# A change to a kernel

A Trainium2 kernel in raw Bass. Each change is traced through the code before it is run; then its result is given, and at the end why.

## The inputs

From the reference program:

~~~python
D_MODEL = 1024
BATCH = 1
SEQ = 512
DEPTH = 2
DEC_BATCH = 8
DEC_SEQ = 8
PAST_LEN = 2048
PAGE_SIZE = 128
N_A = DEPTH // 2
N_B = DEPTH - N_A
MEM_W = D_MODEL // 4
H_MEM = 4
MEM_HD = MEM_W // H_MEM
N_MEM = 256
RET_HD = 128
H_RET = (D_MODEL - MEM_W) // RET_HD
RET_W = H_RET * RET_HD
RET_CHUNK = 128
V_HD = 128
H_MLA = (D_MODEL - MEM_W) // V_HD
MLA_W = H_MLA * V_HD
Q_LORA = 384
KV_LORA = 256
NOPE = 128
ROPE = 64
Q_BLOCK = 128
D_FF = 4 * D_MODEL
ROPE_BASE = 10000.0
EPS = 1e-6
kernel_name = 'yoco_retention_mla_memory_decoder_step'
F32 = jnp.float32
~~~

The reference program's inputs, by name, type and shape:

~~~text
x_prompt: float32 [1, 512, 1024]
x_sample: float32 [8, 8, 1024]
mem_prompt: float32 [1, 256, 1024]
state_ret: float32 [1, 8, 6, 128, 128]
cache_mla: float32 [160, 128, 320]
cache_mem_k: float32 [2, 8, 256, 4, 64]
cache_mem_v: float32 [2, 8, 256, 4, 64]
page_table: int32 [8, 16]
a_norm1: float32 [1, 1024]
a_w_in: float32 [1, 1024, 3328]
a_w_out: float32 [1, 1024, 1024]
b_norm1: float32 [1, 1024]
b_w_in: float32 [1, 1024, 640]
b_q_norm: float32 [1, 384]
b_w_qb: float32 [1, 384, 1152]
b_w_out: float32 [1, 1024, 1024]
kv_norm: float32 [1024]
w_dkv: float32 [1024, 320]
kv_a_norm: float32 [256]
w_uk: float32 [6, 256, 128]
w_uv: float32 [6, 256, 128]
mem_norm: float32 [2, 1024]
w_mem_k: float32 [2, 1024, 256]
w_mem_v: float32 [2, 1024, 256]
mlp_norm: float32 [2, 1024]
w_up: float32 [2, 1024, 4096]
w_down: float32 [2, 4096, 1024]
final_norm: float32 [1024]
~~~

## The kernel

This version passes the check below. Parts that the changes do not touch are left out, as marked.

~~~python
from contextlib import ExitStack
import numpy as np
import concourse.bass as bass
from concourse import mybir
F32 = mybir.dt.float32
F32R = mybir.dt.float32r
I32 = mybir.dt.int32
ALU = mybir.AluOpType
ACT = mybir.ActivationFunctionType
AX = mybir.AxisListType.X
P = 128
D = 1024
KD = D // P
SEQ, NB, TS = 512, 8, 8
NS = NB * TS
ROWS = SEQ + NS
HALF = ROWS // 2
RT = SEQ // P
# ... lines 19 to 21 left out
H_MLA, Q_LORA, KV, NOPE, ROPE = 6, 384, 256, 128, 64
CKR = KV + ROPE
D_FF = 4096
PAST, PAGE = 2048, 128
NPAGES = PAST // PAGE
EPS = 1e-6
MLA_SCALE = float(NOPE + ROPE) ** -0.5
MEM_SCALE = float(MEM_HD) ** -0.5
# ... lines 30 to 38 left out
SLOT = [0] + [(1, 2, 3, 0, 4)[(n - 1) % 5] for n in range(1, CHUNKS)]
Z_SIDES = {3: 0, 5: 1, 7: 2, 8: 3}
GROUP = 8
NGROUP = D_FF // (GROUP * P)
# ... lines 43 to 47 left out
M_MLP = [0, 0]
# ... lines 49 to 55 left out
M_END = M_MLP[1] + 2 * GROUP * NGROUP
NRAW = 4
NSPLIT = 2
LAP = 2 * GROUP
G_A1, G_MEM, G_MLP, G_KVN, G_B1, G_FIN, G_BQ, G_KVA = 0, 8, 24, 40, 48, 56, 64, 67
N_GAIN = 69
# ... lines 62 to 64 left out
A_RES = BASE
A_XH = A_RES + ACTS
A_XL = A_XH + ACTS
A_MH = A_XL + ACTS
A_ML = A_MH + ACTS
# ... lines 70 to 74 left out
A_IDENT = A_MROW + DEPTH * 2 * 512 * 4
A_ONES = A_IDENT + 512
A_GAIN = A_ONES + 512
A_VEC = A_GAIN + 288
A_RSTD = A_VEC + 256
A_SS = A_RSTD + TILE
A_SQ = A_SS + TILE
# ... lines 82 to 88 left out
        self.sem, self.n, self.lap, self.i, self.at = sem, 0, 0, None, 0
# ... lines 90 to 100 left out
def build(nc, t, o):
    with ExitStack() as ctx:
# ... lines 103 to 106 left out
        def sem(name):
            return ctx.enter_context(nc.semaphore(name))
        res = sb("res", [P, KD, ROWS], F32, A_RES)
        xh = sb("xh", [P, KD, ROWS], F32R, A_XH)
        xl = sb("xl", [P, KD, ROWS], F32R, A_XL)
        mh = sb("mh", [P, KD, ROWS], F32R, A_MH)
        ml = sb("ml", [P, KD, ROWS], F32R, A_ML)
# ... lines 114 to 118 left out
        ident = sb("ident", [P, P], F32, A_IDENT)
        ones = sb("ones", [P, P], F32, A_ONES)
        gain = sb("gain", [P, N_GAIN], F32, A_GAIN)
        rstd = sb("rstd", [P, ROWS], F32, A_RSTD)
        ss = sb("ss", [P, ROWS], F32, A_SS)
        sq = sb("sq", [P, ROWS], F32, A_SQ)
# ... lines 125 to 217 left out
        ytmp = sb("ytmp", [P, KD, ROWS], F32, A_XH)
        yrow = [sb(f"yrow{n}", [P, D], F32, A_MH + n * D * 4) for n in range(RT + 1)]
        vec = sb("vec", [P, 64], F32, A_VEC)
        ps = ctx.enter_context(nc.psum_tensor("ps", [P, 8, 512], F32))
        def acc(m, n=HALF):
# ... lines 223 to 227 left out
        acc_ready, acc_free = sem("acc_ready"), sem("acc_free")
# ... lines 229 to 232 left out
        sq_ready, sq_used = sem("sq_ready"), sem("sq_used")
        h_hi, h_lo = sem("h_hi"), sem("h_lo")
        ss_ps, std_ready = sem("ss_ps"), sem("std_ready")
        mem_hi, mem_lo = sem("mem_hi"), sem("mem_lo")
        kv_rows_ps, kv_rows = sem("kv_rows_ps"), sem("kv_rows")
        out_dma, y_out = sem("out_dma"), sem("y_out")
# ... lines 239 to 248 left out
        r_rows, r_act, r_dve, r_kv, r_os, r_state, r_o, r_osb = (
            sem(f"r_{n}") for n in ("rows", "act", "dve", "kv", "os", "state", "o", "osb"))
        r_cent, r_sq, r_var, r_std, r_mix, r_hi, r_lo = (
            sem(f"r_{n}") for n in ("cent", "sq", "var", "std", "mix", "hi", "lo"))
# ... lines 253 to 255 left out
        c_tr, c_row = sem("c_tr"), sem("c_row")
        qa_hi, qa_lo, qr_ready = sem("qa_hi"), sem("qa_lo"), sem("qr_ready")
        kv_ps, kv_act, kv_dve = sem("kv_ps"), sem("kv_act"), sem("kv_dve")
        ab_ps, l_q = sem("ab_ps"), sem("l_q")
        u_sc, u_max, u_exp, u_norm, u_tr, u_pt, u_pv, u_hi, u_lo = (
            sem(f"u_{n}") for n in ("sc", "max", "exp", "norm", "tr", "pt", "pv", "hi", "lo"))
        pg_in = [[sem(f"pg_in{n}_{bb}") for bb in range(2)] for n in range(5)]
        uv_in, uvs_in, table_in = sem("uv_in"), sem("uvs_in"), sem("table_in")
        l_tr, l_keys_act, l_keys_dve, l_new, l_probs, l_back, l_sc, l_max, l_exp, l_alpha, l_pv, l_o, l_fin = (
# ... lines 265 to 270 stand in the diff
            return 5 * (n // 4) + 1 + n % 4
        t_order = []
        for n in range(CHUNKS + 2):
            if n < CHUNKS:
                t_order += [("keys", n, u) for u in range(3)]
            if n % 4 == 1 and n < CHUNKS:
                t_order.append(("new", n // 4, 0))
            if n < CHUNKS:
                t_order += [("keys", n, u) for u in (3, 4)]
# ... lines 280 to 285 left out
        def t_done(what):
            kind, n, u = what
            if kind == "keys":
                return (l_keys_dve, n + 1) if u == 3 else (l_keys_act, 4 * n + min(u, 3) + 1)
            return {"new": l_new, "probs": l_probs, "back": l_back}[kind], n + 1
# ... lines 291 to 295 left out
        def _(sp):
            def load(m, src, i=None, k=KD):
                if m >= NRAW or i is not None:
                    sp.wait_ge(wlo_ready, at(m - NRAW + 1, i))
                sp.dma_start(raw[:, m % NRAW, 0:k, :], src).then_inc(w_loaded[m % NRAW], 16)
            sp.dma_start(ident[:, :], t["c_ident"]).then_inc(mem_in, 16)
            for n in range(2):
                sp.dma_start(memrow[:, n, :], t["mem_prompt"][0, P * n:P * n + P, :]).then_inc(mem_in, 16)
# ... lines 304 to 310 left out
            for h in range(H_RET):
                for part in range(4):
                    load(M_Z + 2 + 4 * h + part, wcols(wa, RET_W * part + P * h))
            def out_and_mlp(layer, w_out):
                for j in range(KD):
                    load(M_OUT[layer] + j, wcols(w_out, P * j))
                m0 = M_MLP[layer]
                up, down = t["w_up"][layer], t["w_down"][layer]
                with sp.Fori(0, NGROUP) as i:
                    for j in range(GROUP):
                        load(m0 + j, up[:, bass.ds(i * (GROUP * P) + j * P, P)].rearrange("(k p) n -> p k n", p=P), i)
                    for j in range(KD):
                        load(m0 + GROUP + j, down[bass.ds(i * (GROUP * P), GROUP * P), P * j:P * j + P].rearrange("(k p) n -> p k n", p=P), i)
# ... lines 324 to 327 left out
            sp.wait_ge(wlo_ready, m - NRAW + 1)
            kr_w = t["w_dkv"][:, KV:CKR].rearrange("(k p) n -> p k n", p=P)
            for n in range(2):
                sp.dma_start(raw[:, m % NRAW, :, 64 * n:64 * n + 64], kr_w).then_inc(w_loaded[m % NRAW], 16)
            for j in range(5):
                load(M_BIN + j, wcols(t["b_w_in"][0], P * j))
            sp.wait_ge(acc_ready, M_KV + 3)
            sp.dma_start(table[:, :], t["page_table"].rearrange("(a b) n -> a (b n)", a=1)).then_inc(table_in, 16)
            sp.wait_ge(table_in, 16)
            def load_pages(n):
                for bb in range(2):
                    for g in range(4):
                        e = (2 * (n // 4) + bb) * NPAGES + 4 * (n % 4) + g
                        page = sp.value_load(table[0:1, e:e + 1], min_val=0, max_val=t["cache_mla"].shape[0] - 1)
                        sp.dma_start(pages[SLOT[n]][bb][:, g, :],
# ... lines 343 to 347 left out
            for j in range(H_MLA // 2):
                m = M_QB + H_MLA + j
                sp.wait_ge(wlo_ready, m - NRAW + 1)
                for n in range(2):
                    c = (NOPE + ROPE) * (2 * j + n) + NOPE
                    sp.dma_start(raw[:, m % NRAW, 0:3, 64 * n:64 * n + 64],
                                 wq[:, c:c + 64].rearrange("(k p) n -> p k n", p=P)).then_inc(w_loaded[m % NRAW], 16)
            sp.wait_ge(acc_ready, M_OUT[1])
            sp.wait_ge(wlo_ready, M_OUT[1])
            for n in range(1, CHUNKS):
                before = [x for x in range(n) if SLOT[x] == SLOT[n]]
                if before:
                    sp.wait_ge(l_pv, chunk_step(before[-1]) + 1)
                elif SLOT[n] == 4:
                    sp.wait_ge(out_dma, 16 * (2 * DEPTH + 2))
                    sp.wait_ge(u_sc, MEM_UNITS)
                load_pages(n)
            sp.wait_ge(l_pv, chunk_step(12) + 1)
# ... lines 366 to 375 stand in the diff
        for m in range(M_END):
            total[m % NRAW] += 32 if m in double else 16
            loaded_value[m] = total[m % NRAW]
        def k_tiles(m):
            return 3 if M_QB <= m < M_OUT[1] else KD
        @block.gpsimd
        def _(pool):
            def put(dst, src):
                pool.dma_start(dst, src).then_inc(out_dma, 16)
                n_out[0] += 1
            pool.dma_start(gain[:, :], t["gains"]).then_inc(gain_in, 16)
            pool.dma_start(ones[:, :], t["c_ones"]).then_inc(gain_in, 16)
            pool.wait_ge(xT_ready, 4)
            for dst, name in ((ropeC, "c_ropeC"), (ropeS, "c_ropeS"),
# ... lines 390 to 392 left out
                d = dst[:, :] if len(dst.shape) == 2 else dst[:, :, :]
# ... lines 394 to 412 left out
            for m in range(KD):
                pool.wait_ge(x_hi, m + 1)
                pool.tensor_scalar(t1[:, :], res[:, m, :], gain[:, G_A1 + m:G_A1 + m + 1], None, ALU.mult).then_inc(pool_own, 1)
# ... lines 416 to 435 left out
            for dst, name in ((ropeCb, "c_ropeCb"), (ropeSb, "c_ropeSb"), (diag, "c_diag"), (newmask, "c_newmask")):
                d = dst[:, :] if len(dst.shape) == 2 else dst[:, :, :]
# ... lines 438 to 447 left out
        def _(pe):
            mm = pe.matmul
            def dense(m, hi, lo, n=HALF, i=None, ready=None, k=None, part=None, half=None):
                k = k or k_tiles(m)
                part = part or range(k)
                if 0 in part and half != 1:
                    pe.wait_ge(wlo_ready, at(m + 1, i))
                    if m >= 2 or i is not None:
                        pe.wait_ge(acc_free, at(m - 1, i))
                s = m % NSPLIT
                cols = ((0, 0),) if n != HALF else ((0, 0), (1, HALF)) if half is None else ((half, HALF * half),)
                for kk in part:
                    if ready is not None:
                        pe.wait_ge(ready[0], ready[1](kk))
                    for nth, (w, x) in enumerate(((wh, hi), (wh, lo), (wl, hi))):
# ... lines 463 to 470 stand in the diff
                pe.wait_ge(sq_used, squares)
                for c in range(2):
                    last = mm(ps[:, 4 + c, 0:HALF], ones[:, :], ss[:, HALF * c:HALF * c + HALF], start=True, stop=True)
                last.then_inc(ss_ps, 1)
            pe.wait_ge(mem_in, 16 * 3)
            for n in range(4 + KD + 1):
                b = n % 8
                if n == 4:
                    pe.wait_ge(x_in, 16 * (RT + 1))
                if n >= 8:
                    pe.wait_ge(xT_taken, n - 7)
                if n < 4:
                    for kk in range(2):
                        for r in range(2):
                            last = pe.transpose(ps[:, b, 256 * kk + P * r:256 * kk + P * r + P],
                                                memrow[:, r, P * (2 * n + kk):P * (2 * n + kk) + P], ident[:, :])
                elif n < 4 + KD:
                    for r in range(RT):
                        last = pe.transpose(ps[:, b, P * r:P * r + P], xrow[:, r, P * (n - 4):P * (n - 4) + P], ident[:, :])
                else:
                    for kk in range(KD):
                        last = pe.transpose(ps[:, b, NS * kk:NS * kk + NS], xsrow[:, P * kk:P * kk + P], ident[0:NS, 0:NS])
# ... lines 493 to 495 left out
            pe.wait_ge(sq_used, KD)
            mm(ps[:, 4, 0:NMEM], ones[:, :], ss[:, 0:NMEM], start=True, stop=True).then_inc(ss_ps, 1)
            for layer in range(DEPTH):
                for j in range(4):
                    dense(M_MEM + 4 * layer + j, lambda kk, col, n: mh[:, kk, NMEM * layer:NMEM * layer + n],
                          lambda kk, col, n: ml[:, kk, NMEM * layer:NMEM * layer + n], n=NMEM,
                          ready=(mem_lo, lambda kk: 8 * layer + kk + 1))
            def kv_to_rows(m):
# ... lines 504 to 506 left out
                for r in range(2):
                    last = pe.transpose(ps[:, 6 + m % 2, P * r:P * r + P], src[:, P * r:P * r + P], ident[:, :])
                last.then_inc(kv_rows_ps, 1)
            stats(2 * KD)
            for j in range(2):
                dense(M_Z + j, tiles(xh), tiles(xl), ready=(x_lo, lambda kk: kk + 1) if j == 0 else None)
                for m in range(4 * j, 4 * j + 4):
                    kv_to_rows(m)
            def mem_step(layer, k):
                mb, u0 = mem[layer], MEM_UNITS * layer
                if k == 0:
                    pe.wait_ge(acc_free, M_OUT[layer])
# ... lines 519 to 624 left out
            def ret_rows(h):
                zq, zk, zv = (z[:, h % 2, x, :] for x in range(3))
                pe.wait_ge(acc_free, M_Z + 2 + 4 * h + 3)
# ... lines 628 to 663 left out
            def ret_sums(h):
                pe.wait_ge(r_sq, h + 1)
                for n in range(RT + 1):
                    rows = P if n < RT else NS
                    last = mm(ps[0:rows, 4, n:n + 64], ss[:, P * n:P * n + rows], ones[:, 0:64], start=True, stop=True)
                last.then_inc(r_var, 1)
            def ret_norm(h):
                pe.wait_ge(r_diag, h + 1)
                for c in range(2):
                    last = mm(ps[:, (4, 7)[c], P:P + HALF], ones[:, :], sq[:, HALF * c:HALF * c + HALF], start=True, stop=True)
                last.then_inc(r_inv, 1)
            def z_tile(h, part, middle=None):
                for ks in (range(KD // 2), range(KD // 2, KD)):
                    dense(M_Z + 2 + 4 * h + part, tiles(xh), tiles(xl), part=ks)
# ... lines 678 to 680 left out
            for h in range(1, H_RET):
                for part, (middle, end) in enumerate(((None, ret_rows), (None, ret_kv), (ret_out, ret_cent), (ret_sums, ret_norm))):
                    z_tile(h, part, middle)
                    if (h, part) == (H_RET - 1, 3):
# ... lines 685 to 692 left out
            def out_and_mlp(layer):
                if layer == 0:
                    pe.wait_ge(me_lo, RT)
                    pe.wait_ge(ms_lo, 2)
                    for part in (range(H_RET - 1), range(H_RET - 1, KD)):
                        for j in range(2):
                            dense(M_OUT[0] + j, tiles(mh), tiles(ml), ready=(r_lo, lambda kk: min(kk + 1, H_RET)), part=part)
                else:
                    pe.wait_ge(uv_lo, 1)
                    for j in range(2):
                        dense(M_OUT[1] + j, tiles(mh), tiles(ml), half=1)
                for j in range(2, KD):
                    dense(M_OUT[layer] + j, tiles(mh), tiles(ml))
                x0 = (8, 24)[layer]
                stats((24, 45)[layer])
                m0, h0 = M_MLP[layer], GROUP * NGROUP * layer
                def group(i, base):
# ... lines 710 to 718 stand in the diff
            stats(32)
            for j in range(3):
                dense(M_KV + j, tiles(xh), tiles(xl), ready=(x_lo, lambda kk: 16 + kk + 1) if j == 0 else None)
            stats(34)
            for j in range(5):
                dense(M_BIN + j, tiles(mh), tiles(ml), ready=(mem_lo, lambda kk: 16 + kk + 1) if j == 0 else None)
            pe.wait_ge(std_ready, 5)
            stats(37)
            def qb_tile(n):
                if n < M_OUT[1] - M_QB:
                    dense(M_QB + n, tiles(xh), tiles(xl), ready=(qa_lo, lambda kk: kk + 1) if n == 0 else None)
            mem_samples(1, qb_tile)
            def turn(n):
# ... lines 732 to 737 left out
                if n <= RT:
                    rows = P if n < RT else NS
                    for c in range(2):
                        pe.transpose(ps[0:rows, bank, P * c:P * c + P], cT[:, c, P * n:P * n + rows], ident[:, :])
                    pe.transpose(ps[0:rows, bank, 2 * P:2 * P + 64], krz[0:64, 0, P * n:P * n + rows], ident[0:64, 0:64]).then_inc(c_tr, 1)
                elif n < TURNS:
                    if n == RT + 1:
                        pe.wait_ge(uk_in, 32)
                    for c in range(2):
                        last = pe.transpose(ps[:, bank, P * c:P * c + P], uk[:, c, n - RT - 1, :], ident[:, :])
                    last.then_inc(uk_tr, 1)
            pe.wait_ge(acc_free, M_OUT[1])
# ... lines 750 to 752 left out
            def key_or_value(e):
                if e >= 4:
                    pe.wait_ge((kv_act, kv_dve)[e % 2], (e - 4) // 2 + 1)
                for c in range(2):
                    if e < H_MLA:
                        last = mm(ps[:, e % 4, 0:SEQ], uk[:, c, e, :], cT[:, c, 0:SEQ], start=(c == 0), stop=(c == 1))
                    else:
                        r, half = (e - H_MLA) // 2, (e - H_MLA) % 2
                        last = mm(ps[:, e % 4, 0:3 * P], cT[:, c, P * r:P * r + P],
                                  uv[:, c, 3 * half:3 * half + 3, :].rearrange("p h v -> p (h v)"), start=(c == 0), stop=(c == 1))
# ... lines 763 to 772 left out
            pe.wait_ge(kv_act, ITEMS // 2)
            pe.wait_ge(kv_dve, ITEMS // 2)
            def unit_scores(q):
                if not 0 <= q < UNITS:
                    return
                if q >= 2:
                    pe.wait_ge(u_exp, q - 1)
# ... lines 780 to 790 left out
            def unit_turn(q):
# ... lines 792 to 794 left out
                if q:
                    pe.wait_ge(u_pt, q)
# ... lines 797 to 805 left out
            def unit_values(q):
                if not 0 <= q < UNITS:
                    return
                pe.wait_ge(u_pt, q + 1)
# ... lines 810 to 823 left out
            def turned(kind, n, u=0):
# ... lines 825 to 830 left out
                if kind == "keys":
                    if u in (0, 2):
                        pe.wait_ge(pg_in[SLOT[n]][u // 2], 64 * SLOT[:n + 1].count(SLOT[n]))
                    for g in range(4):
                        bb, k, two = (4 * u + g) // 10, (4 * u + g) % 10 // 2, g % 2
                        rows = pages[SLOT[n]][bb][:, 2 * two:2 * two + 2, :].rearrange("p g n -> p (g n)")
                        last = pe.transpose(ps[:, bank, P * g:P * g + P], rows[:, P * k:P * k + P], ident[:, :])
                elif kind == "probs":
                    s = chunk_step(n)
                    pe.wait_ge(l_exp, s + 1)
                    for g in range(4):
                        last = pe.transpose(ps[:, bank, P * g:P * g + P], sE[:, s % 2, P * g:P * g + P], ident[:, :])
                elif kind == "new":
                    pe.wait_ge(l_exp, 5 * n + 1)
                    last = pe.transpose(ps[0:NEW, bank, 0:P], sE[:, n % 2, 0:NEW], ident[:, :])
                else:
                    pe.wait_ge(l_fin, n + 1)
# ... lines 848 to 850 left out
            def new_scores(n):
# ... lines 852 to 855 left out
                if s:
                    pe.wait_ge(l_exp, s)
# ... lines 858 to 862 left out
            def page_scores(n):
# ... lines 864 to 867 left out
                pe.wait_ge(l_exp, s)
                pe.wait_ge(l_keys_act, 4 * n + 4)
                pe.wait_ge(l_keys_dve, n + 1)
# ... lines 871 to 878 left out
            def new_values(n):
# ... lines 880 to 882 left out
                pe.wait_ge(l_new, pair + 1)
                if s:
                    pe.wait_ge(l_o, s)
# ... lines 886 to 889 left out
            def page_values(n):
# ... lines 891 to 893 left out
                pe.wait_ge(l_probs, n + 1)
                pe.wait_ge(l_o, s)
                for g in range(4):
                    for bb in range(2):
                        last = mm(ps[64 * bb:64 * bb + 64, 7, 0:KV], sPT[:, s % 2, g, 64 * bb:64 * bb + 64], pages[SLOT[n]][bb][:, g, 0:KV],
# ... lines 899 to 922 left out
            pe.wait_ge(ms_lo, 4)
            dense(M_OUT[1], tiles(mh), tiles(ml), half=0)
            turned("back", PAIRS - 1)
            dense(M_OUT[1] + 1, tiles(mh), tiles(ml), half=0)
            pe.wait_ge(uvs_in, 32)
            pe.wait_ge(l_back, PAIRS)
            pe.wait_ge(l_exp, 5 * PAIRS)
            for h in range(H_MLA):
                for c in range(2):
# ... lines 932 to 952 stand in the diff
            def do(ins, count=own):
                ins.then_inc(count.sem, 1)
                count.n += 1
# ... lines 956 to 962 stand in the diff
                if m >= 2 or i is not None:
                    act.wait_ge(acc_ready, at(m - 1, i))
                k = k_tiles(m)
                do(f(wh[:, m % 2, 0:k, :], raw[:, m % NRAW, 0:k, :], ACT.Copy), C[whi_ready])
            def squares(src, n=ROWS):
                if C[sq_ready].n:
                    act.wait_ge(sq_used, C[sq_ready].n)
                do(f(sq[:, 0:n], src, ACT.Square), C[sq_ready])
            def root(nth, width, out, n=HALF):
                act.wait_ge(ss_ps, nth)
                if n == HALF:
                    do(f(halves(out), ps[:, 4:6, 0:HALF], ACT.Sqrt, bias=EPS, scale=1.0 / width), C[std_ready])
                else:
                    do(f(out, ps[:, 4, 0:n], ACT.Sqrt, bias=EPS, scale=1.0 / width), C[std_ready])
            def head(dst, src, g, count):
                do(f(dst, src, ACT.Copy, scale=gain[:, g:g + 1]), count)
# ... lines 979 to 982 left out
            for kk in range(KD):
                act.wait_ge(xT_taken, kk // 2 + 1)
                squares(memT[:, kk, :], NMEM)
                head(mh[:, kk, 0:NMEM], memT[:, kk, :], G_MEM + kk, C[mem_hi])
            w_head(0)
            root(1, D, rstd[:, 0:NMEM], NMEM)
            for kk in range(KD):
                head(mh[:, kk, NMEM:2 * NMEM], memT[:, kk, :], G_MEM + KD + kk, C[mem_hi])
            act.wait_ge(xT_taken, 4 + KD + 1)
            for m in range(M_MEM, M_Z):
                w_head(m + 1)
                squares(res[:, m, :])
                head(xh[:, m, :], res[:, m, :], G_A1 + m, C[x_hi])
            root(2, D, rstd[:, :])
            for j in range(2):
                w_head(M_Z + j + 1)
                for m in range(4 * j, 4 * j + 4):
                    act.wait_ge(kv_rows_ps, m + 1)
                    col = MEM_W * (m % 4 // 2) + P * (m % 2)
                    do(f(mrow[:, m // 4, :, col:col + P], ps[:, 6 + m % 2, 0:2 * P].rearrange("p (r d) -> p r d", r=2), ACT.Copy), C[kv_rows])
            def mem_step(layer, k):
                mb, u0 = mem[layer], 2 * RT * layer
                if k < 2 * RT:
# ... lines 1006 to 1009 left out
                    for b in range(2):
                        do(f(mb["E"][:, k % 2, b, :], ps[:, k % 2, 256 * b:256 * b + 256], ACT.Exp,
                             bias=vec[:, v + 4 + b:v + 5 + b], scale=MEM_SCALE, accum_out=vec[:, v + 8 + b:v + 9 + b]),
# ... lines 1013 to 1023 left out
            def mem_samples(layer, side):
# ... lines 1025 to 1032 left out
                def heads(G):
                    g = G % 2
                    act.wait_ge(ms_otr, G + 1)
                    for a in range(2):
                        for j in range(2):
                            src = ps[64 * a:64 * a + 64, 7, P * j:P * j + P].rearrange("p (b h t) -> p b h t", b=4, h=H_MEM)[:, :, 2 * j + a, :]
                            dst = mh[64 * a:64 * a + 64, 6 + j, SEQ + 32 * g:SEQ + 32 * g + 32].rearrange("p (b t) -> p b t", b=4)
# ... lines 1040 to 1068 left out
            def ret_sums(h):
                act.wait_ge(r_var, h + 1)
                do(f(vec[:, 40:40 + RT], ps[:, 4, 0:RT], ACT.Sqrt, bias=EPS, scale=1.0 / P))
                do(f(vec[0:NS, 40 + RT:41 + RT], ps[0:NS, 4, RT:RT + 1], ACT.Sqrt, bias=EPS, scale=1.0 / P), C[r_std])
            def ret_norm(h):
                act.wait_ge(r_mix, h + 1)
                do(f(mh[:, h, :], t1[:, :], ACT.Copy), C[r_hi])
            def z_tile(h, part, middle=None):
                m = M_Z + 2 + 4 * h + part
# ... lines 1078 to 1080 left out
                if part == 3:
                    act.wait_ge(acc_free, m + 1)
                    do(f(t2[:, :], t1[:, :], ACT.Tanh, scale=0.5), C[gate_tanh])
            mem_samples(0, lambda n: z_tile(0, Z_SIDES[n]) if n in Z_SIDES else None)
            for h in range(1, H_RET):
                for part, (middle, end) in enumerate(((None, ret_rows), (None, ret_kv), (ret_out, ret_cent), (ret_sums, ret_norm))):
                    z_tile(h, part, middle)
                    if (h, part) == (H_RET - 1, 3):
# ... lines 1089 to 1098 left out
            def out_and_mlp(layer, g_next):
                for j in range(KD):
                    if j:
                        w_head(M_OUT[layer] + j + 1)
                    act.wait_ge(acc_free, M_OUT[layer] + j + 1)
                    squares(res[:, j, :])
                    head(xh[:, j, :], res[:, j, :], G_MLP + 8 * layer + j, C[x_hi])
                root((3, 7)[layer], D, rstd[:, :])
                m0 = M_MLP[layer]
                def group(base, i=None):
                    last = i is None
                    for j in range(GROUP):
                        w_head(m0 + base + j + 1, i)
                        act.wait_ge(acc_free, at(m0 + base + j + 1, i))
                        do(f(t2[:, :], t1[:, :], ACT.Square))
                        do(f(mh[:, j, :], t2[:, :], ACT.Copy), C[h_hi])
                    for j in range(KD):
# ... lines 1116 to 1122 stand in the diff
                                head(xh[:, j, :], res[:, j, :], g_next + j, C[x_hi])
                            else:
                                do(f(ytmp[:, j, :], res[:, j, :], ACT.Copy, scale=gain[:, G_FIN + j:G_FIN + j + 1]), C[y_ready])
                with act.Fori(0, NGROUP - 1) as i:
                    for c, lap in ((own, GROUP), (C[whi_ready], LAP), (C[h_hi], GROUP)):
                        c.enter(i, lap)
                    group(0, i)
                for c in (own, C[whi_ready], C[h_hi]):
                    c.leave(NGROUP - 1)
                group(LAP * (NGROUP - 1))
            out_and_mlp(0, G_KVN)
            root(4, D, rstd[:, :])
            for m in range(M_KV, M_QB):
                w_head(m + 1)
                for kk in range(3 * (m - M_KV), min(3 * (m - M_KV) + 3, KD)):
                    head(mh[:, kk, :], res[:, kk, :], G_B1 + kk, C[mem_hi])
                act.wait_ge(acc_free, m + 1)
# ... lines 1140 to 1158 left out
            for e in range(0, ITEMS, 2):
                act.wait_ge(kv_ps, e + 1)
                if e < H_MLA:
                    do(f(kn[:, e, :], ps[:, e % 4, 0:SEQ], ACT.Copy), C[kv_act])
                else:
                    r, half = (e - H_MLA) // 2, (e - H_MLA) % 2
                    do(f(vrowB[:, r, 3 * P * half:3 * P * half + 3 * P], ps[:, e % 4, 0:3 * P], ACT.Copy), C[kv_act])
            def unit_exp(q):
# ... lines 1167 to 1172 left out
                if q < MEM_UNITS:
                    for b in range(2):
                        do(f(mE[:, q % 2, 256 * b:256 * b + 256], ps[:, q % 2, 256 * b:256 * b + 256], ACT.Exp,
                             bias=vec[:, v + 4 + b:v + 5 + b], scale=MEM_SCALE, accum_out=vec[:, v + 8 + b:v + 9 + b]),
# ... lines 1177 to 1199 left out
            def keys(n, u):
# ... lines 1201 to 1206 left out
                do(f(cTs[n % 2][:, 4 * u:4 * u + 4, :], ps[:, 4 + x % 2, :].rearrange("p (g k) -> p g k", g=4), ACT.Copy), C[l_keys_act])
            def new_probs(n):
# ... lines 1209 to 1214 left out
                do(f(sPT[0:NEW, s % 2, 0, :], ps[0:NEW, 4 + x % 2, 0:P], ACT.Copy), C[l_new])
            def sample_exp(s):
                act.wait_ge(l_max, s + 1)
                if s >= 2:
                    old = t_at["new", (s - 2) // 5, 0] if (s - 2) % 5 == 0 else t_at["probs", 4 * ((s - 2) // 5) + (s - 2) % 5 - 1, 0]
                    act.wait_ge(l_tr, old + 1)
                    act.wait_ge(l_o, s - 1)
                width = CHUNK if s % 5 else NEW
                do(f(sE[:, s % 2, 0:width], ps[:, 6, 0:width], ACT.Exp, bias=vec[:, 32 + s % 3:33 + s % 3], scale=MLA_SCALE,
                     accum_out=vec[:, 36 + s % 2:37 + s % 2]), C[l_exp])
                if s % 5:
                    do(f(vec[:, 38 + s % 2:39 + s % 2], vec[:, 32 + (s - 1) % 3:33 + (s - 1) % 3], ACT.Exp,
                         bias=vec[:, 32 + s % 3:33 + s % 3], scale=-1.0), C[l_alpha])
# ... lines 1228 to 1240 left out
                if 0 <= n < CHUNKS and n % 4 == 0:
                    sample_exp(5 * (n // 4))
                unit_exp(2 * n + 1)
                unit_exp(2 * (n + 1))
            unit_values(UNITS - 1)
            act.wait_ge(l_pv, chunk_step(13) + 1)
            w_head(M_OUT[1])
            w_head(M_OUT[1] + 1)
# ... lines 1249 to 1262 stand in the diff
            def do(ins, count=own):
                ins.then_inc(count.sem, 1)
                count.n += 1
                dve.wait_ge(count.sem, count.value())
# ... lines 1267 to 1273 stand in the diff
                dve.wait_ge(whi_ready, at(m + 1, i))
                k = k_tiles(m)
                do(tt(wl[:, m % 2, 0:k, :], raw[:, m % NRAW, 0:k, :], wh[:, m % 2, 0:k, :].bitcast(F32), ALU.subtract), C[wlo_ready])
            def tail(dst, src, g, hi, count):
                do(stt(dst, src, gain[:, g:g + 1], hi.bitcast(F32), ALU.mult, ALU.subtract), count)
            def add_squares(first, n=ROWS):
                dve.wait_ge(sq_ready, C[sq_used].n + 1)
                if first is None:
                    do(tt(ss[:, 0:n], ss[:, 0:n], sq[:, 0:n], ALU.add), C[sq_used])
                else:
                    if first:
                        dve.wait_ge(ss_ps, first)
                    do(copy(ss[:, 0:n], sq[:, 0:n]), C[sq_used])
            def invert(nth, out):
                dve.wait_ge(std_ready, nth)
                do(dve.reciprocal(out, out))
            def scaled(m, out, r):
                dve.wait_ge(acc_ready, m + 1)
                do(tt(halves(out), acc(m), halves(r), ALU.mult), C[acc_free])
# ... lines 1293 to 1295 left out
            def memory_tail(layer, kk):
                dve.wait_ge(mem_hi, KD * layer + kk + 1)
                c = NMEM * layer
                tail(ml[:, kk, c:c + NMEM], memT[:, kk, :], G_MEM + 8 * layer + kk, mh[:, kk, c:c + NMEM], C[mem_lo])
# ... lines 1300 to 1303 left out
            for n in range(4, 4 + KD + 1):
                dve.wait_ge(xT_ready, n + 1)
                if n < 4 + KD:
                    do(copy(res[:, n - 4, 0:SEQ], ps[:, n % 8, :]), C[xT_taken])
                else:
                    do(copy(res[:, :, SEQ:ROWS], ps[:, n % 8, :].rearrange("p (k r) -> p k r", k=KD)), C[xT_taken])
# ... lines 1310 to 1312 left out
            for m in range(M_MEM, M_Z):
# ... lines 1314 to 1317 left out
                dve.wait_ge(acc_ready, m + 1)
                dst = kT[:, m // 4, m % 2, :] if m % 4 < 2 else vT[:, 2 * (m // 4) + m % 2, :]
# ... lines 1320 to 1418 left out
            def ret_kv(h):
# ... lines 1420 to 1425 left out
                for half in range(2):
                    part = s0[:, 4 * half:4 * half + 4, :]
# ... lines 1428 to 1447 left out
            def z_tile(h, part, middle=None):
# ... lines 1449 to 1452 left out
                dst = z[:, h % 2, part, :]
                if part < 2:
                    dve.wait_ge(acc_ready, m + 1)
# ... lines 1456 to 1461 left out
                else:
                    scaled(m, t1[:, :], rstd[:, :])
                    dve.wait_ge(gate_tanh, h + 1)
                    do(stt(dst, t2[:, :], 1.0, t1[:, :], ALU.add, ALU.mult))
            do(dve.memset(sq[NS:P, SEQ:ROWS], 0.0))
# ... lines 1467 to 1469 left out
            for h in range(1, H_RET):
                for part, (middle, end) in enumerate(((None, ret_rows), (None, ret_kv), (ret_out, ret_cent), (ret_sums, ret_norm))):
                    z_tile(h, part, middle)
                    if (h, part) == (H_RET - 1, 3):
# ... lines 1474 to 1483 left out
            def add_residual(m, j, i=None):
                dve.wait_ge(acc_ready, at(m + 1, i))
                do(tt(halves(res[:, j, :]), halves(res[:, j, :]), acc(m), ALU.add), C[acc_free])
            def out_and_mlp(layer, g_next):
                for j in range(KD):
# ... lines 1489 to 1493 left out
                    tail(xl[:, j, :], res[:, j, :], G_MLP + 8 * layer + j, xh[:, j, :], C[x_lo])
                invert((3, 7)[layer], rstd[:, :])
                m0, h0 = M_MLP[layer], GROUP * NGROUP * layer
                def group(base, i=None):
                    last = i is None
                    for j in range(GROUP):
                        m = m0 + base + j
                        w_tail(m + 1, i)
                        dve.wait_ge(acc_ready, at(m + 1, i))
                        do(stt(halves(t1[:, :]), acc(m), 0.0, halves(rstd[:, :]), ALU.max, ALU.mult), C[acc_free])
                        dve.wait_ge(h_hi, at(h0 + base // 2 + j + 1, i, GROUP))
                        do(tt(ml[:, j, :], t2[:, :], mh[:, j, :].bitcast(F32), ALU.subtract), C[h_lo])
                    for j in range(KD):
# ... lines 1507 to 1512 stand in the diff
                            if g_next is not None:
                                dve.wait_ge(x_hi, C[x_lo].n + 1)
                                tail(xl[:, j, :], res[:, j, :], g_next + j, xh[:, j, :], C[x_lo])
                with dve.Fori(0, NGROUP - 1) as i:
                    for c, lap in ((C[wlo_ready], LAP), (C[acc_free], LAP), (C[h_lo], GROUP)):
                        c.enter(i, lap)
                    group(0, i)
                for c in (C[wlo_ready], C[acc_free], C[h_lo]):
                    c.leave(NGROUP - 1)
                group(LAP * (NGROUP - 1))
            out_and_mlp(0, G_KVN)
            invert(4, rstd[:, :])
            def rotary(m, outs, r, signal):
                dve.wait_ge(acc_ready, m + 1)
                do(tt(halves(t1[:, :]), acc(m), halves(ropeCb[:, :]), ALU.mult))
                for a in range(4):
                    b = 32 * (a ^ 1)
                    do(tt(halves(t2[32 * a:32 * a + 32, :]), acc(m)[b:b + 32], halves(ropeSb[b:b + 32, :]), ALU.mult), C[acc_free] if a == 3 else own)
                do(tt(t1[:, :], t1[:, :], t2[:, :], ALU.add))
                for nth, (out, a, b) in enumerate(outs):
                    do(tt(out, t1[a:b, :], r[a:b, :], ALU.mult), signal if nth == len(outs) - 1 else own)
            dve.wait_ge(b_in, 16 * 4)
            for m in range(M_KV, M_QB):
                w_tail(m + 1)
                for kk in range(3 * (m - M_KV), min(3 * (m - M_KV) + 3, KD)):
                    dve.wait_ge(mem_hi, 16 + kk + 1)
                    tail(ml[:, kk, :], res[:, kk, :], G_B1 + kk, mh[:, kk, :], C[mem_lo])
# ... lines 1540 to 1542 left out
                elif m == M_KV + 2:
                    do(dve.memset(krz[:, :, :], 0.0))
                    rotary(m, ((krz[0:64, 0, :], 0, 64), (krz[64:P, 1, :], 64, P)), rstd[:, :], own)
                elif m < M_BIN + 3:
# ... lines 1547 to 1572 left out
            for k in range(ITEMS):
                if k <= RT:
                    rows = P if k < RT else NS
# ... lines 1576 to 1580 left out
                if k % 2:
# ... lines 1582 to 1584 left out
                    else:
                        r, half = (k - H_MLA) // 2, (k - H_MLA) % 2
# ... lines 1587 to 1593 left out
            def latent_queries(half, which, c, count=own):
                rows, src = (slice(0, P), slice(0, P)) if half is None else (slice(64 * half[0], 64 * half[0] + 64), slice(64 * half[1], 64 * half[1] + 64))
# ... lines 1596 to 1620 left out
            def unit_norm(q):
# ... lines 1622 to 1624 left out
                dve.wait_ge(u_exp, q + 1)
# ... lines 1626 to 1633 left out
            def unit_values(q):
                if not 0 <= q < UNITS or (q < MEM_UNITS and q % 2 == 0):
                    return
                dve.wait_ge(u_hi, evicted(q))
# ... lines 1638 to 1669 left out
            def sample_max(s):
# ... lines 1671 to 1677 left out
                else:
                    do(ts(vec[:, 32 + s % 3:33 + s % 3], vec[:, 35:36], -MLA_SCALE, None, ALU.mult), C[l_max])
            def sample_update(s):
                dve.wait_ge(l_pv, s + 1)
                total = vec[:, 36 + s % 2:37 + s % 2]
                if s % 5 == 0:
                    do(copy(vec[:, 40:41], total))
                    do(copy(sA[:, :], ps[:, 7, 0:KV]), C[l_o])
                else:
                    dve.wait_ge(l_alpha, s - s // 5)
                    alpha = vec[:, 38 + s % 2:39 + s % 2]
                    do(stt(vec[:, 40:41], vec[:, 40:41], alpha, total, ALU.mult, ALU.add))
                    do(stt(sA[:, :], sA[:, :], alpha, ps[:, 7, 0:KV], ALU.mult, ALU.add), C[l_o])
                if s % 5 == 4:
                    do(dve.reciprocal(vec[:, 41:42], vec[:, 40:41]))
                    if s >= 5:
                        dve.wait_ge(l_tr, t_at["back", s // 5 - 1, 0] + 1)
                    do(ts(sO[:, :], sA[:, :], vec[:, 41:42], None, ALU.mult), C[l_fin])
# ... lines 1696 to 1713 left out
                    back(n // 4 - 1)
                unit_max(2 * (n + 1))
            probs(CHUNKS - 1)
            unit_values(UNITS - 1)
            w_tail(M_OUT[1])
            sample_update(chunk_step(CHUNKS - 1))
            w_tail(M_OUT[1] + 1)
            back(PAIRS - 1)
            dve.wait_ge(uv_hi, 1)
# ... lines 1723 to 1735 stand in the diff
        pos = np.concatenate([np.arange(SEQ), np.tile(PAST + np.arange(TS), NB)]).astype(f)
        inv = (f(10000.0) ** (-np.arange(half, dtype=f) / f(half))).astype(f)
        ang = (pos[None, :] * inv[:, None]).astype(f)
        cos, sin = np.cos(ang).astype(f), np.sin(ang).astype(f)
        return np.tile(np.concatenate([cos, cos]), (heads, 1)), np.tile(np.concatenate([sin, -sin]), (heads, 1))
    c = {}
    c["c_ident"] = np.eye(P, dtype=f)
    c["c_ones"] = np.ones((P, P), f)
    c["c_cent"] = (np.eye(P) - 1.0 / P).astype(f)
# ... lines 1745 to 1770 left out
_OUTS = [("y_p", (1, SEQ, D)), ("y_s", (NB, TS, D)), ("ret_p", (1, 1, H_RET, P, P)), ("ckr_p", (1, SEQ, CKR)),
# ... lines 1772 to 1787 left out
~~~

## The check

Each version is built for the chip and then run in the instruction-level simulator with its race detector on. The run must end, and the outputs must be finite and agree with the reference within bounds. A version can fail by a data race, a semaphore race, a deadlock, NaN or inf, wrong values, a read of memory that it has not written, or a refusal by the build. The simulator fills memory that was never written with NaN and refuses most reads of bytes that still belong to an earlier tile. The race detector takes semaphore waits and drains, with what follows from them, as order. Queue order serves between TensorE's matmuls and transposes, except in the row-tile case below; on another engine it does not order a compute instruction's write after an earlier compute instruction's read, whatever the distance. It also counts as data races, when nothing orders them, two engines on one PSUM bank and 32-partition quadrant, reads included; two matmuls from different row tiles of one tiling mode into one bank and quadrant; and two Pool instructions in which different Q7 cores both read or both write the same 16 partitions, the cores being counted from each operand's start partition. A wait on an engine's compute instruction covers its earlier compute instructions. Most reads of SBUF or PSUM bytes last written under another tensor's name are refused, padding included.

## Change 1, to the kernel above

~~~diff
--- before.py
+++ after.py
@@ -265,6 +265,7 @@
             sem(f"l_{n}") for n in ("tr", "keys_act", "keys_dve", "new", "probs", "back", "sc", "max", "exp", "alpha", "pv", "o", "fin"))
         uv_ps, uv_hi, uv_lo = sem("uv_ps"), sem("uv_hi"), sem("uv_lo")
         y_ready, y_rms, y_inv, y_tr, y_row_act, y_row_dve = sem("y_ready"), sem("y_rms"), sem("y_inv"), sem("y_tr"), sem("y_row_act"), sem("y_row_dve")
+        left_ready, y_res, y_sq, y_ss, y_out_act = sem("left_ready"), sem("y_res"), sem("y_sq"), sem("y_ss"), sem("y_out_act")
         block = ctx.enter_context(nc.Block())
         n_out = [0]
         def chunk_step(n):
@@ -366,10 +367,10 @@
             out_and_mlp(1, t["b_w_out"][0])
             for n in range(RT + 1):
                 sp.wait_ge(y_row_dve, n + 1)
-                sp.wait_ge(y_row_act, n + 1)
                 dst = o["y_p"][0, P * n:P * n + P, :] if n < RT else o["y_s"].rearrange("b t d -> (b t) d")
-                sp.dma_start(dst, yrow[n][0:P if n < RT else NS, :]).then_inc(y_out, 16)
+                sp.dma_start(dst[:, 0:512], yrow[n][0:P if n < RT else NS, 0:512]).then_inc(y_out, 16)
             sp.wait_ge(y_out, 16 * (RT + 1))
+            sp.wait_ge(y_out_act, 16 * (RT + 1))
         loaded_value = {}
         double = {M_KV + 2} | {M_QB + H_MLA + j for j in range(H_MLA // 2)}
         total = [0] * NRAW
@@ -463,8 +464,8 @@
                         for c, col in cols:
                             last = mm(ps[:, 2 * (m % 2) + c, 0:n], w[:, s, kk, :], x(kk, col, n),
                                       start=(kk == 0 and nth == 0), stop=(kk == k - 1 and nth == 2))
-                if k - 1 in part and half != 0:
-                    last.then_inc(acc_ready, 1)
+                if k - 1 in part:
+                    last.then_inc(left_ready if half == 0 else acc_ready, 1)
             def tiles(a):
                 return lambda kk, col, n: a[:, kk, col:col + n]
             def stats(squares):
@@ -710,9 +711,11 @@
                     for j in range(GROUP):
                         dense(m0 + base + j, tiles(xh), tiles(xl), i=i, k=KD,
                               ready=(x_lo, lambda kk: x0 + kk + 1) if j == 0 else None)
-                    for j in range(KD):
+                    for j in range(KD - 1):
                         dense(m0 + base + GROUP + j, tiles(mh), tiles(ml), i=i, k=KD,
                               ready=(h_lo, lambda kk: at(h0 + base // 2 + kk + 1, i, GROUP)) if j == 0 else None)
+                    for half in range(2):
+                        dense(m0 + base + LAP - 1, tiles(mh), tiles(ml), i=i, k=KD, half=half)
                 with pe.Fori(0, NGROUP) as i:
                     group(i, 0)
             out_and_mlp(0)
@@ -932,21 +935,24 @@
                     last = mm(ps[:, 6, NS * h:NS * h + NS], uvs[:, c, h, :], ols[:, c, h, :], start=(c == 0), stop=(c == 1))
             last.then_inc(uv_ps, 1)
             out_and_mlp(1)
-            pe.wait_ge(sq_used, 53)
-            for r in range(RT + 1):
-                rows = P if r < RT else NS
-                last = mm(ps[0:rows, 7, 64 * r:64 * r + 64], ss[:, P * r:P * r + rows], ones[:, 0:64], start=True, stop=True)
-            last.then_inc(ss_ps, 1)
-            pe.wait_ge(acc_free, M_END)
-            pe.wait_ge(y_ready, KD)
-            for n in range(2 * (RT + 1)):
-                r, g = n // 2, n % 2
-                rows = P if r < RT else NS
-                if n >= 7:
-                    pe.wait_ge((y_row_dve, y_row_act)[(n - 7) % 2], (n - 7) // 2 + 1)
-                for j in range(4):
-                    last = pe.transpose(ps[0:rows, n % 7, P * j:P * j + P], ytmp[:, 4 * g + j, P * r:P * r + rows], ident[:, :])
-                last.then_inc(y_tr, 1)
+            for first, stop in ((0, 2), (2, RT + 1)):
+                pe.wait_ge(y_ss, 1 if first == 0 else 2)
+                if first:
+                    pe.wait_ge(y_rms, 1)
+                for r in range(first, stop):
+                    rows = P if r < RT else NS
+                    last = mm(ps[0:rows, 7, 64 * r:64 * r + 64], ss[:, P * r:P * r + rows], ones[:, 0:64], start=True, stop=True)
+                last.then_inc(ss_ps, 1)
+                pe.wait_ge(acc_free, M_END - 1)
+                pe.wait_ge(y_ready, KD if first == 0 else KD + 1)
+                for n in range(2 * first, 2 * stop):
+                    r, g = n // 2, n % 2
+                    rows = P if r < RT else NS
+                    if n >= 7:
+                        pe.wait_ge((y_row_dve, y_row_act)[(n - 7) % 2], (n - 7) // 2 + 1)
+                    for j in range(4):
+                        last = pe.transpose(ps[0:rows, (n + 4) % 7, P * j:P * j + P], ytmp[:, 4 * g + j, P * r:P * r + rows], ident[:, :])
+                    last.then_inc(y_tr, 1)
         @block.scalar
         def _(act):
             own = Count(act_own)
@@ -956,7 +962,7 @@
                 act.wait_ge(count.sem, count.value())
             C = {s: Count(s) for s in (whi_ready, x_hi, sq_ready, h_hi, std_ready, mem_hi, kv_rows, gate_tanh, me_exp, me_pt,
                                        me_hi, ms_exp, ms_pt, ms_hi, r_act, r_os, r_osb, r_sq, r_std, r_hi, qa_hi,
-                                       kv_act, u_exp, u_pt, u_hi, l_keys_act, l_new, l_exp, l_alpha, uv_hi, y_ready, y_rms, y_row_act)}
+                                       kv_act, u_exp, u_pt, u_hi, l_keys_act, l_new, l_exp, l_alpha, uv_hi, y_ready, y_rms, y_row_act, y_sq)}
             f = act.activation
             def w_head(m, i=None):
                 act.wait_ge(w_loaded[m % NRAW], at(loaded_value[m], i, 16 * LAP // NRAW))
@@ -1116,7 +1122,15 @@
                         m = m0 + base + GROUP + j
                         if m + 1 < M_END:
                             w_head(m + 1, i)
-                        if last:
+                        if last and m == M_END - 1:
+                            for c in range(2):
+                                part = slice(HALF * c, HALF * c + HALF)
+                                act.wait_ge(y_res, c + 1)
+                                if c == 0:
+                                    act.wait_ge(sq_used, C[sq_ready].n)
+                                do(f(sq[:, part], res[:, j, part], ACT.Square), C[y_sq])
+                                do(f(ytmp[:, j, part], res[:, j, part], ACT.Copy, scale=gain[:, G_FIN + j:G_FIN + j + 1]), C[y_ready])
+                        elif last:
                             act.wait_ge(acc_free, m + 1)
                             squares(res[:, j, :])
                             if g_next is not None:
@@ -1249,14 +1263,19 @@
             act.wait_ge(uv_ps, 1)
             do(f(mh[:, 0:H_MLA, SEQ:ROWS], ps[:, 6, 0:H_MLA * NS].rearrange("p (h r) -> p h r", h=H_MLA), ACT.Copy), C[uv_hi])
             out_and_mlp(1, None)
-            act.wait_ge(ss_ps, 8)
-            do(f(vec[:, 48:48 + RT], ps[:, 7, 0:64 * RT:64], ACT.Sqrt, bias=EPS, scale=1.0 / D))
-            do(f(vec[0:NS, 48 + RT:49 + RT], ps[0:NS, 7, 64 * RT:64 * RT + 1], ACT.Sqrt, bias=EPS, scale=1.0 / D), C[y_rms])
-            act.wait_ge(y_inv, 1)
-            for r in range(RT + 1):
-                rows = P if r < RT else NS
-                act.wait_ge(y_tr, 2 * r + 2)
-                do(f(yrow[r][0:rows, 512:D], ps[0:rows, (2 * r + 1) % 7, :], ACT.Copy, scale=vec[0:rows, 56 + r:57 + r]), C[y_row_act])
+            for first, stop in ((0, 2), (2, RT + 1)):
+                act.wait_ge(ss_ps, 8 if first == 0 else 9)
+                full = min(stop, RT)
+                do(f(vec[:, 48 + first:48 + full], ps[:, 7, 64 * first:64 * full:64], ACT.Sqrt, bias=EPS, scale=1.0 / D), own if first else C[y_rms])
+                if first:
+                    do(f(vec[0:NS, 48 + RT:49 + RT], ps[0:NS, 7, 64 * RT:64 * RT + 1], ACT.Sqrt, bias=EPS, scale=1.0 / D), C[y_rms])
+                act.wait_ge(y_inv, 1 if first == 0 else 2)
+                for r in range(first, stop):
+                    rows = P if r < RT else NS
+                    act.wait_ge(y_tr, 2 * r + 2)
+                    do(f(yrow[r][0:rows, 512:D], ps[0:rows, (2 * r + 5) % 7, :], ACT.Copy, scale=vec[0:rows, 56 + r:57 + r]), C[y_row_act])
+                    dst = o["y_p"][0, P * r:P * r + P, 512:D] if r < RT else o["y_s"].rearrange("b t d -> (b t) d")[:, 512:D]
+                    act.dma_start(dst, yrow[r][0:rows, 512:D]).then_inc(y_out_act, 16)
         @block.vector
         def _(dve):
             own = Count(dve_own)
@@ -1267,7 +1286,7 @@
             C = {s: Count(s) for s in (wlo_ready, acc_free, xT_taken, sq_used, mem_lo, x_lo, h_lo,
                                        me_max, me_norm, me_lo, ms_q, ms_kT, ms_max, ms_o, ms_lo, r_dve, r_state, r_diag, r_mix, r_lo,
                                        c_done, c_row, qa_lo, qr_ready, uk_T, kv_dve, l_q, u_max, u_norm, u_lo,
-                                       l_keys_dve, l_probs, l_back, l_max, l_o, l_fin, uv_lo, y_inv, y_row_dve)}
+                                       l_keys_dve, l_probs, l_back, l_max, l_o, l_fin, uv_lo, y_inv, y_row_dve, y_res, y_ss)}
             C[x_lo].n = KD
             tt, stt, ts, copy = dve.tensor_tensor, dve.scalar_tensor_tensor, dve.tensor_scalar, dve.tensor_copy
             def w_tail(m, i=None):
@@ -1507,6 +1526,14 @@
                         m = m0 + base + GROUP + j
                         if m + 1 < M_END:
                             w_tail(m + 1, i)
+                        if last and m == M_END - 1:
+                            for c in range(2):
+                                dve.wait_ge(*((acc_ready, M_END) if c else (left_ready, 2 * NGROUP + 2)))
+                                part = slice(HALF * c, HALF * c + HALF)
+                                do(tt(res[:, j, part], res[:, j, part], ps[:, 2 * (m % 2) + c, 0:HALF], ALU.add), C[y_res])
+                                dve.wait_ge(y_sq, c + 1)
+                                do(tt(ss[:, part], ss[:, part], sq[:, part], ALU.add), C[y_ss])
+                            continue
                         add_residual(m, j, i)
                         if last:
                             add_squares((3, 7)[layer] if j == 0 else None)
@@ -1723,13 +1750,16 @@
             do(tt(ml[:, 0:H_MLA, SEQ:ROWS], ps[:, 6, 0:H_MLA * NS].rearrange("p (h r) -> p h r", h=H_MLA),
                   mh[:, 0:H_MLA, SEQ:ROWS].bitcast(F32), ALU.subtract), C[uv_lo])
             out_and_mlp(1, None)
-            dve.wait_ge(y_rms, 1)
-            do(dve.reciprocal(vec[:, 56:56 + RT], vec[:, 48:48 + RT]))
-            do(dve.reciprocal(vec[0:NS, 56 + RT:57 + RT], vec[0:NS, 48 + RT:49 + RT]), C[y_inv])
-            for r in range(RT + 1):
-                rows = P if r < RT else NS
-                dve.wait_ge(y_tr, 2 * r + 1)
-                do(ts(yrow[r][0:rows, 0:512], ps[0:rows, 2 * r % 7, :], vec[0:rows, 56 + r:57 + r], None, ALU.mult), C[y_row_dve])
+            for first, stop in ((0, 2), (2, RT + 1)):
+                dve.wait_ge(y_rms, 1 if first == 0 else 2)
+                full = min(stop, RT)
+                do(dve.reciprocal(vec[:, 56 + first:56 + full], vec[:, 48 + first:48 + full]), own if first else C[y_inv])
+                if first:
+                    do(dve.reciprocal(vec[0:NS, 56 + RT:57 + RT], vec[0:NS, 48 + RT:49 + RT]), C[y_inv])
+                for r in range(first, stop):
+                    rows = P if r < RT else NS
+                    dve.wait_ge(y_tr, 2 * r + 1)
+                    do(ts(yrow[r][0:rows, 0:512], ps[0:rows, (2 * r + 4) % 7, :], vec[0:rows, 56 + r:57 + r], None, ALU.mult), C[y_row_dve])
 def constants():
     f = np.float32
     def rope_tables(half, heads):
~~~

### Trace

**Step 1. Hunks in order.**
- Semaphores `left_ready, y_res, y_sq, y_ss, y_out_act` are added.
- SP stores only columns 0:512 of `yrow[n]`, drops its `y_row_act` wait, and waits `y_out_act` at the end.
- `dense` now increments `left_ready` for `half == 0`.
- The PE MLP group splits its last down tile into two halves, for both layers and all groups.
- The PE tail runs in two parts, r = 0,1 and r = 2..4, with banks `(n + 4) % 7`.
- ACT: `y_sq` counter; the last tile is handled per half; tail in two parts; ACT issues DMAs of columns 512:D.
- DVE: `y_res`, `y_ss` counters; the last residual is done per half without `acc_free`; tail in two parts.

**Step 2. Is `2 * NGROUP + 2` the right `left_ready` value?**
NGROUP = 4096/1024 = 4. Every call with `half=0` increments: layer 0's loop gives 4, `dense(M_OUT[1], ..., half=0)` and `dense(M_OUT[1] + 1, ..., half=0)` give 2, and layer 1's loop gives 4. The tenth is the left half of tile M_END-1, and DVE waits for 10. Only PE increments it, and its matmuls complete in order, so value 10 can mean nothing else.

**Step 3. Does the split disturb other tiles?**
`half=0` does the `wlo_ready` and `acc_free` waits; `half=1` skips them and follows in queue order. Both halves use `wh[:, s]` and `wl[:, s]`. `acc_ready` rises only on half 1, once per tile as before, so ACT's overwrite of the split slot (`acc_ready, at(m - 1, i)`) still comes after both halves. Half 0 writes bank `2 * (m % 2)`, half 1 the next bank, each with its own start and stop. The `h_lo` waits for all kk sit on j = 0, which remains in `range(KD - 1)`.

**Step 4. Which banks does the last tile use?**
Tile numbers follow from the printed loops, assuming contiguous constants: M_Z = 8, M_OUT[0] = 34, M_MLP[0] = 42, M_KV = 106, M_BIN = 109, M_QB = 114, M_OUT[1] = 123, M_MLP[1] = 131, M_END = 195. The assignments are partly left out. Tile 194 is even, so its left half is in bank 0 and its right half in bank 1; tile 193 is in banks 2 and 3. DVE reads bank 0 while PE may write bank 1, which is a different bank, so there is no collision.

**Step 5. Last tile on DVE and ACT.**
At j = 6 both run the head and tail of weight 194, so PE gets `wlo_ready` 195; its `acc_free` 193 comes from tile 192. DVE then adds tile 193 (`acc_free` 194) and adds the squares of j = 6. At j = 7, c = 0, it waits `left_ready` 10, writes `res[:, 7, 0:288]`, and `y_res` = 1.
ACT waits for `y_res` 1 and `sq_used` >= `C[sq_ready].n`. The old total was 53; without this tile it is 52 on both engines, so the wait is satisfiable and protects both halves of `sq` from the j = 6 read. ACT writes `sq` left, `y_sq` = 1, then `ytmp` left, `y_ready` = 7 + 1 = 8. DVE waits `y_sq` 1 and adds into `ss` left, `y_ss` = 1.
For c = 1: `acc_ready` M_END, `y_res` 2, `y_sq` 2, `y_ready` 9, `y_ss` 2. All slices are disjoint from the left ones. The `tensor_tensor` has one PSUM input, shape [128, 288], which is legal. Layer 0 never has m == M_END - 1, and the Fori bodies have `last` false.

**Step 6. PE, first part.**
`y_ss` 1: sums for r = 0,1 read `ss` columns 0..255, inside the first 288. They write bank 7, columns 0..127, and `ss_ps` becomes 8, the value ACT used before. Then come `acc_free` 194, which is met although tile 194 never increments it, and `y_ready` 8. Transposes n = 0..3 read `ytmp` columns 0..255 of all eight tiles, while ACT may still write column 288 onward of tile 7.
Banks are 4, 5, 6, 0. Could bank 0 still be read by DVE? Its reader is the c = 0 residual, which precedes `y_res` 1, which precedes `y_ready` 8. Bank 1, which DVE may be reading for c = 1, is untouched here. Banks 4 and 5 were read by `root(7)` on ACT, and bank 6 by the earlier `uv` evacuations, all before counts PE now has.

**Step 7. PE, second part.**
It waits `y_ss` 2 and `y_rms` 1. The second is the one that matters for bank 7: ACT reads columns 0 and 64 there, and `y_rms` 1 is on that read, so the new writes at 128..319 do not collide. `start=True` clears bits, not data, and ACT has already read the first columns. `ss_ps` = 9. `y_ready` 9 implies `y_res` 2, so bank 1 is free for n = 4.
The rest: n = 5 bank 2, n = 6 bank 3, n = 7 bank 4 after `y_row_dve` 1, n = 8 bank 5 after `y_row_act` 1, n = 9 bank 6 after `y_row_dve` 2.
Readers: DVE `(2r + 4) % 7` gives 4, 6, 1, 3, 5 for n = 0, 2, 4, 6, 8. ACT `(2r + 5) % 7` gives 5, 0, 2, 4, 6 for n = 1, 3, 5, 7, 9. Both match the writers, and the reuse waits name the right engines.

**Step 8. The statistics columns.**
First: `vec[:, 48:50]` from `0:128:64`, two elements, on `y_rms` 1. DVE inverts to 56:58 with `y_inv` 1. Second: full = 4, `vec[:, 50:52]` from `128:256:64` on `own`, then `vec[0:64, 52:53]` from column 256, `y_rms` 2. DVE writes 58:60, then 60:61, `y_inv` 2. Every scale read, 56 + r, is written before its wait is met.

**Step 9. Is there a cycle?**
PE part two needs `y_rms` 1, which needs `ss_ps` 8, issued in part one. ACT part one needs `y_inv` 1 and `y_tr` 2 and 4; PE has given 4. DVE part one needs `y_tr` 1 and 3. `y_ss` 2 comes before DVE's tail and needs only PE's finished half 1 and ACT's c = 1, which precedes ACT's tail. Part two then advances the same way up to `y_tr` 10. No cycle appears.

**Step 10. `yrow` over `mh` and `ml`.**
`yrow[r]` starts in `mh`, which the right half of tile 194 reads. The first `yrow` write waits `y_tr` 1, whose transpose is after that half in PE's order, so the reads are over. DVE's earlier reads of `mh` are behind `h_lo`, which PE waited for.

**Step 11. Output DMAs.**
SP reads columns 0:512, written by DVE under `y_row_dve`. ACT's `dma_start` follows a `do` that waits for its own completion, covering 512:D. The Trainium skill's DMA page makes ACT an HWDGE issuer, so this plain FP32 copy is legal. Destinations are disjoint halves of each row. The only waits are for full totals, 80 on each semaphore, so a mix of partial counts cannot mislead. Five more semaphores are added, though the total is not fully printed.

**Step 12. Weighing.**
The riskiest new access is PE's transpose n = 3 into bank 0 while the right half may still be pending. `pe.wait_ge(y_ready, KD if first == 0 else KD + 1)` orders it after DVE's left read and holds bank 1 back until the second part. Nothing printed fails, so a pass is forecast; what remains open is unseen constants and counts in the omitted lines.

Verdict before the run: it passes the check (chance of passing: 88 in 100).

### Result

The version passed the check. It also gave the right result on a Trainium2 chip.

## Why change 1 passed

A near version failed with a data race:

~~~text
PsumBankConflict: PSUM bank conflict (core 0): Activation READ(ps) and the earlier PE WRITE(ps) both use PSUM bank 7, partitions 0-31, and nothing orders them: the earlier instruction is PE instruction #10578 and engine Activation is only synchronized with PE instructions through #10560.
Prior Instruction I-9638 :  PE Matmult out=[dt.float32@ps_set+3776:[[4096, 128], [1, 64]]] in=[dt.float32@ones_60_set:[[128, 128], [1, 64]], dt.float32@ss_63_set+384:[[576, 128], [1, 128]]] start_tensor_calc=True stop_tensor_calc=True tile_size=(128, 128) tile_position=(0, 0) 
[cut]
~~~

From that version to this one:

~~~diff
--- before.py
+++ after.py
@@ -938,9 +938,11 @@
             for first, stop in ((0, 2), (2, RT + 1)):
                 pe.wait_ge(y_ss, 1 if first == 0 else 2)
+                if first:
+                    pe.wait_ge(y_rms, 1)
                 for r in range(first, stop):
                     rows = P if r < RT else NS
                     last = mm(ps[0:rows, 7, 64 * r:64 * r + 64], ss[:, P * r:P * r + rows], ones[:, 0:64], start=True, stop=True)
                 last.then_inc(ss_ps, 1)
-                pe.wait_ge(acc_free, M_END - 1 if first == 0 else M_END)
+                pe.wait_ge(acc_free, M_END - 1)
                 pe.wait_ge(y_ready, KD if first == 0 else KD + 1)
                 for n in range(2 * first, 2 * stop):
~~~

The weak place is PSUM bank 7. PE writes the first sums to columns 0 and 64 onward, raises `ss_ps` to 8, and ACT reads `ps[:, 7, 64 * first:64 * full:64]`. PE can reach the second part's sums, which go to the same bank at columns 128 to 319, while that read is still running. `pe.wait_ge(y_ss, 2)` does not cover it: `y_ss` comes from DVE after the last residual and square, both ahead of ACT's Sqrt.

The line that keeps it right is `if first: pe.wait_ge(y_rms, 1)`, since `C[y_rms]` is raised by that Sqrt itself. The near version lacked it. Its message names a PE matmul at `ps_set+3776` with input `ss_63_set+384`: 3776 = 7 · 512 + 192 and 384 = 128 · 3, so r = 3, a second-part sum. The ACT read is not printed; it is likely the first Sqrt, because the second one waits for `ss_ps` 9. Columns are disjoint, but the rule counts bank and quadrant. The message and the Trainium skill's PSUM page both state it.

The near version also waited for `acc_free` M_END in the second part. The last tile's `continue` skips `add_residual`, so the count stops at M_END - 1 and that wait would hang (not run).

The trace in hindsight. The forecast was right. Step 7 decided it: it puts `y_rms` 1 on ACT's bank 7 read and keeps the writes at 128..319 behind it, which is the near version's fault. Step 6 adds that `acc_free` reaches only 194, the point of the other changed line. Step 12 named a different access, the bank 0 transpose, as the riskiest. Step 4 rested on constants partly left out; recounted from the loops, 34, 42, 106, 109, 114, 123, 131 and 195 hold. The pass settles the doubts about unseen counts and the semaphore total, and the chip run gave the right result.

To carry over. When a PE reduction is split in two and both parts share a PSUM bank, check that the second part's writes are ordered after the other engine's read of the first part, as by a wait on a semaphore raised by that read, even where the columns differ. When a tile stops raising a counter, recheck every wait on its old final value.
